# A change to a kernel

A Trainium2 kernel in raw Bass. Each change is traced through the code before it is run; then its result is given, and at the end why.

## The inputs

From the reference program:

~~~python
D_MODEL = 1024
BATCH = 1
SEQ = 1024
DEPTH = 2
MEM_LEN = 256
N_EVEN = (DEPTH + 1) // 2
N_ODD = DEPTH // 2
EPS = 1e-6
NEG = -1e30
Q_BLOCK = 128
HY_WIDTH = D_MODEL // 2
HY_ORDER = 2
HY_EMB = 33
HY_BANDS = (HY_EMB - 1) // 2
HY_FILT_HIDDEN = 64
HY_CONV = 3
HY_DECAY_TARGET = 1e-2
HY_FAST_PCT = 0.3
HY_SLOW_PCT = 1.5
HY_FILT_STD = 0.02
DIFF_WIDTH = D_MODEL // 2
DIFF_HEADS = 4
DIFF_HEAD_DIM = DIFF_WIDTH // DIFF_HEADS // 2
E_IN = 3 * HY_WIDTH + 3 * DIFF_WIDTH
E_MIX = HY_WIDTH + DIFF_WIDTH
WIN = 128
GQA_HEADS = 16
GQA_KV = 4
GQA_HD = 64
GQA_GROUP = GQA_HEADS // GQA_KV
O_Q = GQA_HEADS * GQA_HD
O_KV = GQA_KV * GQA_HD
O_IN = O_Q + 2 * O_KV
X_HEADS = 4
X_HD = 128
X_W = X_HEADS * X_HD
N_GROUPS = 4
EXP_PER_GROUP = 8
N_EXPERTS = N_GROUPS * EXP_PER_GROUP
TOP_K = 2
EXP_HIDDEN = 512
MOE_BLOCK = 128
kernel_name = 'hybrid_hyena_diffattn_swa_hmoe_encoder'
F32 = jnp.float32
~~~

The reference program's inputs, by name, type and shape:

~~~text
x: float32 [1, 1024, 1024]
mem: float32 [1, 256, 1024]
e_norm: float32 [1, 1024]
e_w_in: float32 [1, 1024, 3072]
e_conv_w: float32 [1, 3, 1536]
e_conv_b: float32 [1, 1536]
e_filt_w1: float32 [1, 33, 64]
e_filt_b1: float32 [1, 64]
e_filt_w2: float32 [1, 64, 64]
e_filt_b2: float32 [1, 64]
e_filt_w3: float32 [1, 64, 2048]
e_filt_freq: float32 [1, 64]
e_hy_bias: float32 [1, 2, 512]
e_lam: float32 [1, 4, 64]
e_subln: float32 [1, 128]
e_w_out: float32 [1, 1024, 1024]
o_norm: float32 [1, 1024]
o_w_in: float32 [1, 1024, 1536]
o_sink: float32 [1, 16]
o_w_out: float32 [1, 1024, 1024]
c_norm: float32 [2, 1024]
c_wq: float32 [2, 1024, 512]
c_wkv: float32 [2, 1024, 1024]
c_wo: float32 [2, 512, 1024]
f_norm: float32 [2, 1024]
f_w_grp: float32 [2, 1024, 4]
f_b_grp: float32 [2, 4]
f_w_exp: float32 [2, 1024, 32]
f_b_exp: float32 [2, 32]
f_w_gate: float32 [2, 32, 1024, 512]
f_w_up: float32 [2, 32, 1024, 512]
f_w_down: float32 [2, 32, 512, 1024]
g_mem: float32 [1024]
g_final: float32 [1024]
~~~

## The kernel

This version passes the check below. Parts that the changes do not touch are left out, as marked.

~~~python
from contextlib import ExitStack
import numpy as np
import concourse.bass as bass
from concourse import mybir
from concourse.alu_op_type import AluOpType as ALU
ACT = mybir.ActivationFunctionType
F32 = mybir.dt.float32
I32 = mybir.dt.int32
U32 = mybir.dt.uint32
AX_X = mybir.AxisListType.X
P = 128
S = 1024
D = 1024
NB = S // P
KC = D // P
BANK = 512
# ... lines 17 to 19 left out
M_LEN = 256
XH = 4
NE = 32
# ... lines 23 to 30 left out
HT0 = X0 + NB * D
MT0 = HT0 + KC * S
ID0 = MT0 + KC * S
ST0 = ID0 + P
# ... lines 35 to 39 left out
class Steps:
    def __init__(self, sem):
        self.sem, self.k, self.i, self.per = sem, 0, None, 0
    def enter(self, i, per):
        self.i, self.per, self.k0 = i, per, self.k
    def leave(self, trips):
        assert self.k - self.k0 == self.per, (self.k - self.k0, self.per)
        self.k, self.i = self.k0 + trips * self.per, None
    def tick(self):
        self.k += 1
        return 1
# ... lines 51 to 53 left out
class Core:
    def __init__(self, nc, stack):
        self.nc = nc
        self.A = stack.enter_context(nc.sbuf_tensor("sbuf", [P, TOTAL], F32))
        self.PS = stack.enter_context(nc.psum_tensor("psum", [P, 8 * BANK], F32))
        self.pool_dma = iter([stack.enter_context(nc.semaphore(f"pool_dma{n}")) for n in range(31)])
    def a(self, at, n, p0=0, p1=P):
        return self.A[p0:p1, at:at + n]
    def dyn(self, at, n, p0=0, p1=P):
        return self.A[p0:p1, bass.ds(at, n)]
    def bank(self, b, n=BANK, p0=0, p1=P, at=0):
        return self.PS[p0:p1, b * BANK + at:b * BANK + at + n]
    def ident(self, n=P):
        return self.A[0:n, ID0:ID0 + n]
# ... lines 68 to 73 left out
    def sem(self, name):
        s = self.stack.enter_context(self.nc.semaphore(f"{self.name}_{name}"))
        self.sems.append(s)
        return s
# ... lines 78 to 100 left out
def norm_transpose(nc, m, name, gain, src, dst, nblk, stats=True, h_dram=None):
# ... lines 102 to 104 left out
    sq0 = W0 + 2 * D
    with Phase(nc, name) as ph:
# ... lines 107 to 110 left out
        with ph.block() as block:
# ... lines 112 to 125 left out
            def _(act):
                if stats:
                    for b in range(nblk):
                        if b >= 2:
                            act.wait_ge(squared, b - 1)
                        nc.scalar.activation(m.a(sq0 + (b % 2) * D, D), m.a(src + b * D, D), ACT.Square,
                                             accum_out=m.a(ST0 + b, 1)).then_inc(squared, 1)
# ... lines 133 to 172 left out
def project_add(nc, m, name, w, nfc, reload=None, gain=None, h_dram=None, router=None):
    ww = W0
    sq0 = W0 + nfc * D
# ... lines 176 to 178 left out
    with Phase(nc, name) as ph:
        w_in = [ph.sem(f"w_in{c}") for c in range(nfc)]
# ... lines 181 to 184 left out
        with ph.block() as block:
# ... lines 186 to 287 left out
            def _(act):
# ... lines 289 to 298 left out
                for blk in range(NB):
# ... lines 300 to 302 left out
                    nc.scalar.activation(m.a(sq0 + (blk % 2) * D, D), m.a(X0 + blk * D, D), ACT.Square,
                                         accum_out=m.a(ST0 + blk, 1)).then_inc(squared, 1)
# ... lines 305 to 312 left out
FQ = 2 * 2 * 4 * P
def filter_taps(nc, m, d):
# ... lines 315 to 319 left out
    v0 = w20 + P
    w30 = v0 + 8
    dec0 = w30 + 4 * HW
    with Phase(nc, "taps") as ph:
# ... lines 324 to 327 left out
        with ph.block() as block:
# ... lines 329 to 342 left out
            def _(pe):
# ... lines 344 to 354 left out
                for o in range(2):
                    for j in range(8):
                        for q in range(2):
# ... lines 358 to 360 left out
                            at = a20 + 2 * P * (j % 4) + j // 4
# ... lines 362 to 407 left out
def filter_spectrum(nc, m, d, o, k_dram):
# ... lines 409 to 412 left out
    with Phase(nc, f"spectrum{o}") as ph:
        f_in = [ph.sem("f_in0"), ph.sem("f_in1")]
        dft, odd, k_ok = ph.sem("dft"), ph.sem("odd"), ph.sem("k_ok")
# ... lines 416 to 469 left out
def hyena_project(nc, m, d):
    w0 = U0 + 12 * S
# ... lines 472 to 474 left out
    with Phase(nc, "hyproj") as ph:
        cw_in = ph.sem("cw_in")
        w_in = [ph.sem("w_in0"), ph.sem("w_in1")]
        summed, copied, conved, dve_s = ph.sem("summed"), ph.sem("copied"), ph.sem("conved"), ph.sem("dve")
        with ph.block() as block:
            @block.sync
            def _(sp):
# ... lines 482 to 487 left out
                with sp.Fori(0, 6) as i:
                    for s in range(2):
                        sp.wait_ge(summed, 2 * i + s + 1)
                        sp.dma_start(m.a(w0 + s * KC * P, KC * P).rearrange("p (c n) -> p c n", c=KC),
                                     w_ap[:, :, bass.ds((2 * i + s) * P, P)]).then_inc(w_in[s], 16)
            @block.tensor
            def _(pe):
                pe.sem_inc(summed, 2)
                with pe.Fori(0, 6) as i:
                    for s in range(2):
                        pe.wait_ge(w_in[s], 16 * i + 16)
# ... lines 499 to 506 left out
            def _(act):
                act.sem_inc(copied, 2)
                with act.Fori(0, 6) as i:
                    for s in range(2):
                        act.wait_ge(summed, 2 * i + s + 3)
                        act.wait_ge(conved, 2 * i + s + 1)
                        nc.scalar.activation(m.a(raw0 + s * S, S), m.bank(2 * s, S),
                                             ACT.Copy).then_inc(copied, 1)
            @block.vector
            def _(dve):
                dve.sem_inc(conved, 2)
                dve.wait_ge(cw_in, 64)
                st = Steps(dve_s)
                with dve.Fori(0, 6) as i:
                    st.enter(i, 4)
                    for s in range(2):
# ... lines 523 to 525 left out
                        nc.vector.tensor_scalar(m.dyn(U0 + b * S, S), m.a(raw0 + s * S, S), tap(1), tap(3),
                                                ALU.mult, ALU.add).then_inc(dve_s, st.tick())
                        dve.wait_ge(dve_s, st.n)
                        left = m.dyn(U0 + b * S + 1, S - 1)
                        nc.vector.scalar_tensor_tensor(out=left, in0=m.a(raw0 + s * S, S - 1),
                                                       scalar=tap(0), in1=left, op0=ALU.mult,
                                                       op1=ALU.add).then_inc(dve_s, st.tick())
                        dve.wait_ge(dve_s, st.n)
                        right = m.dyn(U0 + b * S, S - 1)
                        nc.vector.scalar_tensor_tensor(out=right, in0=m.a(raw0 + s * S + 1, S - 1),
                                                       scalar=tap(2), in1=right, op0=ALU.mult,
                                                       op1=ALU.add).then_inc(conved, 1)
                    st.leave(6)
def long_conv(nc, m, d, o, k_dram):
# ... lines 540 to 545 left out
    pr0 = HT0
    f0, k0 = X0, X0 + 2 * FQ
    g0 = MT0
    with Phase(nc, f"conv{o}") as ph:
# ... lines 550 to 554 left out
        xs_ok, y_ok, inv, gated, dve_s = ph.sem("xs_ok"), ph.sem("y_ok"), ph.sem("inv"), ph.sem("gated"), ph.sem("dve")
        with ph.block() as block:
            @block.sync
            def _(sp):
# ... lines 559 to 561 left out
                with sp.Fori(0, QT_N // 2) as i:
                    for s in range(2):
# ... lines 564 to 567 left out
                        sp.dma_start(m.a(k0 + s * FQ, FQ), k_dram[bass.ds(4 * o + 2 * i + s, 1), :, :]
                                     .rearrange("a p n -> (a p) n")).then_inc(k_in[s], 16)
            @block.gpsimd
            def _(pool):
                for q in range(QT_N):
                    if q >= 2:
                        pool.wait_ge(inv, q - 1)
                    pool.dma_start(m.a(g0 + (q % 2) * FQ, FQ), d["c_idft"][q]).then_inc(g_in[q % 2], 16)
            @block.tensor
            def _(pe):
                pe.sem_inc(dft, 2)
                for j in range(8):
                    for c in range(4):
                        at = U0 + c * S + 2 * P * (j % 4) + j // 4
                        t = nc.tensor.transpose(m.bank(j, P, at=c * P), m.A[:, at:at + 2 * P - 1:2],
                                                m.ident())
                    t.then_inc(turned, 1)
                pe.wait_ge(time_ok, 8)
                with pe.Fori(0, QT_N // 2) as i:
# ... lines 587 to 597 left out
                for q in range(QT_N):
# ... lines 599 to 608 left out
                    t.then_inc(inv, 1)
            @block.scalar
            def _(act):
                for j in range(8):
                    act.wait_ge(turned, j + 1)
                    nc.scalar.activation(m.a(zt0 + j * HW, HW), m.bank(j), ACT.Copy).then_inc(time_ok, 1)
                with act.Fori(0, QT_N // 2) as i:
                    for s in range(2):
                        act.wait_ge(dft, 2 * i + s + 3)
                        act.wait_ge(xs_ok, 2 * i + s + 2)
                        odd_sums = m.bank(4 * s, 4 * BANK).rearrange("p (a b n) -> p a b n", a=2, b=2)
                        nc.scalar.activation(m.a(odd0, 2 * HW).rearrange("p (a n) -> p a n", a=2),
                                             odd_sums[:, :, 1, :], ACT.Copy).then_inc(odd, 1)
            @block.vector
            def _(dve):
                dve.sem_inc(xs_ok, 2)
                dve.sem_inc(y_ok, 2)
                st = Steps(dve_s)
                with dve.Fori(0, QT_N // 2) as i:
                    st.enter(i, 14)
                    for s in range(2):
                        dve.wait_ge(odd, 2 * i + s + 1)
                        even = m.bank(4 * s, 4 * BANK).rearrange("p (a b n) -> p a b n", a=2, b=2)[:, :, 0, :]
                        odd_c = m.a(odd0, 2 * HW).rearrange("p (a n) -> p a n", a=2)
                        x = m.a(xs0, FQ).rearrange("p (a b n) -> p a b n", a=2, b=2)
                        nc.vector.tensor_tensor(x[:, :, 0, :], even, odd_c, ALU.add).then_inc(dve_s, st.tick())
# ... lines 635 to 639 left out
                        kc, ks = m.a(k0 + s * FQ, 2 * HW), m.a(k0 + s * FQ + 2 * HW, 2 * HW)
# ... lines 641 to 650 left out
                        nc.vector.tensor_tensor(tb, xc, xs, ALU.add).then_inc(dve_s, st.tick())
                        dve.wait_ge(dve_s, st.n)
                        y = m.a(t0, FQ).rearrange("p (a b n) -> p a b n", a=2, b=2)
                        pr = m.dyn(pr0 + (2 * i + s) * FQ, FQ).rearrange("p (a b n) -> p a b n", a=2, b=2)
                        nc.vector.tensor_tensor(pr[:, :, 0, :], y[:, :, 0, :], y[:, :, 1, :], ALU.add)
                        nc.vector.tensor_tensor(pr[:, :, 1, :], y[:, :, 0, :], y[:, :, 1, :],
                                                ALU.subtract).then_inc(y_ok, 1)
                    st.leave(QT_N // 2)
                dve.wait_ge(b_in, 16)
                dve.wait_ge(inv, QT_N)
                for c in range(4):
                    for par in range(2):
                        at = c * S + par
                        z = m.A[:, U0 + at:U0 + at + S - 1:2]
                        g = m.A[:, U0 + (4 * o + 4) * S + at:U0 + (4 * o + 4) * S + at + S - 1:2]
                        to = z if o == 0 else m.A[:, MT0 + at:MT0 + at + S - 1:2]
                        tmp = m.a(t0 + (par * 2) * HW, HW)
                        nc.vector.scalar_tensor_tensor(out=tmp, in0=z, scalar=m.a(bias0 + c, 1),
                                                       in1=m.bank(2 * c + par), op0=ALU.mult,
                                                       op1=ALU.add).then_inc(dve_s, st.tick())
                        dve.wait_ge(dve_s, st.n)
                        nc.vector.tensor_tensor(to, tmp, g, ALU.mult).then_inc(gated, 1)
def diff_attention(nc, m, d, y_dram):
    DW = 3 * 512
    w0 = W0
    q0 = w0 + 3 * KC * P
    k0, vt0, v0 = q0 + S, q0 + 2 * S, q0 + 3 * S
    mh0 = v0 + S
    MHN = 2 * S - P
    e0 = mh0 + MHN
    at0 = e0 + 4 * S
    oa0 = at0 + 2 * S
    sub0 = oa0 + S
    l0 = sub0 + P
    sm0 = l0 + 384
    sq0 = sm0 + 32
    zero0 = sq0 + P
    assert zero0 + D <= TOTAL
    lam_init = 0.8 - 0.6 * float(np.exp(-0.3 * 0))
    SCALE = 64 ** -0.5
    w_ap = d["e_w_in"][0].rearrange("(c p) n -> p c n", p=P)
# ... lines 692 to 699 stand in the diff
        pv, o_ok, var_ok, rooted = ph.sem("pv"), ph.sem("o_ok"), ph.sem("var_ok"), ph.sem("rooted")
        normed, o_turned, mixed = ph.sem("normed"), ph.sem("o_turned"), ph.sem("mixed")
        passed = ph.sem("passed")
        zeroed, cleared = ph.sem("zeroed"), ph.pool_dma(m)
        with ph.block() as block:
            @block.gpsimd
            def _(pool):
                first = 2 * S // P
                nc.gpsimd.memset(m.a(zero0, D), 0.0).then_inc(zeroed, 1)
                pool.wait_ge(zeroed, 1)
                with pool.Fori(first, NBLK) as j:
                    pool.dma_start(y_dram[bass.ds(j * P, P), :], m.a(zero0, D)).then_inc(cleared, 16)
                pool.wait_ge(cleared, 16 * (NBLK - first))
            @block.sync
            def _(sp):
                sp.dma_start(m.a(l0, 256), row(d["e_lam"][0].rearrange("a n -> (a n)"))).then_inc(loaded, 16)
                sp.dma_start(m.a(sub0, P), row(d["e_subln"][0])).then_inc(loaded, 16)
# ... lines 717 to 810 stand in the diff
                def tick(x):
                    x.then_inc(dve_s, st.tick())
                    dve.wait_ge(dve_s, st.n)
                dve.sem_inc(maxed, 2)
                dve.wait_ge(loaded, 48)
                nc.vector.tensor_tensor(m.a(l0, 64), m.a(l0, 64), m.a(l0 + 64, 64), ALU.mult)
                tick(nc.vector.tensor_tensor(m.a(l0 + 128, 64), m.a(l0 + 128, 64), m.a(l0 + 192, 64), ALU.mult))
                nc.vector.reduce_sum(m.a(l0 + 368, 1), m.a(l0, 64), AX_X)
                nc.vector.reduce_sum(m.a(l0 + 369, 1), m.a(l0 + 128, 64), AX_X).then_inc(lam_s, 1)
                dve.wait_ge(lam_e, 1)
                neg_lam = m.a(l0 + 372, 1)
# ... lines 822 to 855 stand in the diff
                    dve.wait_ge(rooted, i + 1)
                    tick(nc.vector.reciprocal(m.a(ST0 + 24, NB), m.a(ST0 + 24, NB)))
                    for u in range(NB):
                        o = m.a(oa0 + u * P, P)
                        x = nc.vector.scalar_tensor_tensor(out=o, in0=o, scalar=m.a(ST0 + 24 + u, 1),
# ... lines 861 to 867 stand in the diff
    w0 = W0
    q0 = w0 + NT * KC * P
    k0 = q0 + HG * S
    v0 = k0 + S
    mh0 = v0 + S
    e0 = mh0 + 2 * HG * WINW
    pt0 = e0 + 2 * 8 * WINW
    oa0 = pt0 + 2 * 2 * WINW
    sk0 = oa0 + 2 * 4 * P
    sm0 = sk0 + 32
    assert sm0 + 128 <= TOTAL, sm0 + 128 - TOTAL
    SCALE = HD ** -0.5
    w_ap = d["o_w_in"][0].rearrange("(c p) n -> p c n", p=P)
    STEPS = 2 * HG
    def keys(u):
        return max(u - 1, 0), min(u + 1, NB - 1)
    with Phase(nc, "gqa") as ph:
        loaded = ph.sem("loaded")
        w_in = [ph.sem(f"w_in{t}") for t in range(NT)]
        proj = [ph.sem(f"proj{t}") for t in range(NT)]
        qkv_ok, v_turned, v_ok = ph.sem("qkv_ok"), ph.sem("v_turned"), ph.sem("v_ok")
        dve_s, scored, maxed, neg_ok = ph.sem("dve"), ph.sem("scored"), ph.sem("maxed"), ph.sem("neg_ok")
        exped, p_turned, pt_ok, pv = ph.sem("exped"), ph.sem("p_turned"), ph.sem("pt_ok"), ph.sem("pv")
        o_ok, o_turned, mixed, sink_e = ph.sem("o_ok"), ph.sem("o_turned"), ph.sem("mixed"), ph.sem("sink_e")
        passed = ph.sem("passed")
        vt = q0
        with ph.block() as block:
            @block.sync
            def _(sp):
                sp.dma_start(m.a(sk0, 16), row(d["o_sink"][0])).then_inc(loaded, 16)
                sp.dma_start(m.a(mh0, 2 * HG * WINW), d["c_window"]).then_inc(loaded, 16)
                with sp.Fori(0, 2) as i:
                    for t in (5, 4, 0, 1, 2, 3):
                        sp.wait_ge(proj[t], i + 1)
                        if t < HG:
                            for g in range(2):
                                sp.dma_start(m.a(w0 + t * KC * P, KC * P)
                                             .rearrange("p (c n) -> p c n", c=KC)[:, :, 64 * g:64 * g + 64],
                                             w_ap[:, :, bass.ds(i * 512 + g * 256 + t * 64, 64)])\
                                    .then_inc(w_in[t], 16)
                        else:
                            sp.dma_start(m.a(w0 + t * KC * P, KC * P).rearrange("p (c n) -> p c n", c=KC),
                                         w_ap[:, :, bass.ds(i * P + 1024 + (t - 4) * 256, P)])\
                                .then_inc(w_in[t], 16)
            @block.tensor
            def _(pe):
                for t in range(NT):
                    pe.sem_inc(proj[t], 1)
                with pe.Fori(0, 2) as i:
                    def project(t, b):
                        pe.wait_ge(w_in[t], (32 if t < HG else 16) * (i + 1))
                        for h in range(2):
                            for c in range(KC):
                                x = nc.tensor.matmul(m.bank(b + h), m.a(w0 + (t * KC + c) * P, P),
                                                     m.a(HT0 + c * S + h * BANK, BANK),
                                                     start=(c == 0), stop=(c == KC - 1))
                        x.then_inc(proj[t], 1)
                    pe.wait_ge(mixed, 8 * i + 1)
                    project(5, 0)
                    project(4, 2)
                    project(0, 4)
                    project(1, 6)
                    pe.wait_ge(qkv_ok, 6 * i + 1)
                    for j in range(NB):
                        x = nc.tensor.transpose(m.bank(0, P, at=j * P), m.a(vt + j * P, P), m.ident())
                    x.then_inc(v_turned, 1)
                    pe.wait_ge(qkv_ok, 6 * i + 2)
                    project(2, 2)
                    pe.wait_ge(v_ok, i + 1)
                    project(3, 0)
                    pe.wait_ge(qkv_ok, 6 * i + 6)
                    def scores(n):
                        j, u0 = n // 2, 4 * (n % 2)
                        for u in range(u0, u0 + 4):
                            a, z = keys(u)
                            for s in range(2):
                                pe.wait_ge(maxed, 64 * i + 8 * n + 2 * (u - u0) + s + 1)
                                nc.tensor.matmul(m.bank(2 * (u % 2) + s, (z - a + 1) * P),
                                                 m.a(q0 + j * S + u * P, P, 64 * s, 64 * s + 64),
                                                 m.a(k0 + a * P, (z - a + 1) * P, 64 * s, 64 * s + 64),
                                                 start=True, stop=True).then_inc(scored, 1)
                    def turn_probs(n, u, s):
                        a, z = keys(u)
                        k = 8 * n + 2 * (u % 4) + s
                        pe.wait_ge(exped, 64 * i + k + 1)
                        pe.wait_ge(pt_ok, 64 * i + k + 1)
                        for b in range(z - a + 1):
                            x = nc.tensor.transpose(
                                m.bank(4 + s, P, at=b * P),
                                m.a(e0 + (n % 2) * 8 * WINW + (2 * (u % 4) + s) * WINW + b * P, P),
                                m.ident())
                        x.then_inc(p_turned, 1)
                    def weigh(n, u, s):
# ... lines 961 to 963 left out
                        if k % 8 == 0:
                            pe.wait_ge(o_ok, 8 * i + n + 1)
                        for b in range(z - a + 1):
                            x = nc.tensor.matmul(
                                m.bank(6, HD, at=(u % 4) * P + s * HD),
                                m.a(pt0 + ((u % 2) * 2 + s) * WINW + b * P, P),
                                m.a(v0 + (a + b) * P + s * HD, HD),
                                start=(b == 0), stop=(b == z - a))
                        x.then_inc(pv, 1)
# ... lines 973 to 980 left out
                    def turn_outputs(n):
                        pe.wait_ge(o_ok, 8 * i + n + 2)
                        pe.wait_ge(mixed, 8 * i + n + 1)
                        for u in range(4):
                            x = nc.tensor.transpose(m.bank(7, P, at=u * P),
                                                    m.a(oa0 + (n % 2) * 4 * P + u * P, P), m.ident())
                        x.then_inc(o_turned, 1)
                    scores(0)
                    for n in range(STEPS):
                        if n + 1 < STEPS:
                            scores(n + 1)
                        outputs(n)
                        if n >= 1:
                            turn_outputs(n - 1)
                    turn_outputs(STEPS - 1)
            @block.scalar
            def _(act):
                act.sem_inc(mixed, 1)
                act.sem_inc(pt_ok, 2)
                with act.Fori(0, 2) as i:
                    act.wait_ge(proj[5], i + 2)
                    nc.scalar.activation(m.a(vt, S), m.bank(0, S), ACT.Copy).then_inc(qkv_ok, 1)
                    act.wait_ge(proj[4], i + 2)
                    nc.scalar.activation(m.a(k0, S), m.bank(2, S), ACT.Copy).then_inc(qkv_ok, 1)
                    act.wait_ge(v_turned, i + 1)
                    nc.scalar.activation(m.a(v0, S), m.bank(0, S), ACT.Copy).then_inc(v_ok, 1)
                    for t, b in ((0, 4), (1, 6), (2, 2), (3, 0)):
                        act.wait_ge(proj[t], i + 2)
                        nc.scalar.activation(m.a(q0 + t * S, S), m.bank(b, S), ACT.Copy).then_inc(qkv_ok, 1)
                    def exps(n):
                        act.wait_ge(neg_ok, 8 * i + n + 1)
                        u0 = 4 * (n % 2)
                        c = sm0 + 64 * (n % 2)
                        nc.scalar.activation(m.a(c + 24, 8), m.a(c + 24, 8), ACT.Exp).then_inc(sink_e, 1)
                        for u in range(u0, u0 + 4):
                            a, z = keys(u)
                            for s in range(2):
                                k = 2 * (u - u0) + s
                                e = m.a(e0 + (n % 2) * 8 * WINW + k * WINW, (z - a + 1) * P)
                                nc.scalar.activation(e, e, ACT.Exp, bias=m.a(c + 8 + k, 1), scale=SCALE,
                                                     accum_out=m.a(c + 16 + k, 1)).then_inc(exped, 1)
                    def moves(n):
                        u0 = 4 * (n % 2)
                        for u in range(u0, u0 + 4):
                            a, z = keys(u)
                            for s in range(2):
                                k = 8 * n + 2 * (u - u0) + s
                                act.wait_ge(p_turned, 64 * i + k + 1)
                                nc.scalar.activation(m.a(pt0 + ((u % 2) * 2 + s) * WINW, (z - a + 1) * P),
                                                     m.bank(4 + s, (z - a + 1) * P),
                                                     ACT.Copy).then_inc(pt_ok, 1)
                    def mix(n):
                        act.wait_ge(o_turned, 8 * i + n + 1)
                        nc.scalar.activation(m.dyn(MT0 + i * 4 * S + (n // 2) * S + (n % 2) * BANK, BANK),
                                             m.bank(7), ACT.Copy).then_inc(mixed, 1)
# ... lines 1036 to 1044 left out
            def _(dve):
                st = Steps(dve_s)
                def tick(x):
                    x.then_inc(dve_s, st.tick())
                    dve.wait_ge(dve_s, st.n)
                dve.sem_inc(maxed, 4)
                dve.sem_inc(o_ok, 1)
                dve.wait_ge(loaded, 32)
                with dve.Fori(0, 2) as i:
# ... lines 1054 to 1056 left out
                    def head(n):
# ... lines 1058 to 1061 left out
                        for u in range(u0, u0 + 4):
                            a, z = keys(u)
                            for s in range(2):
                                k = 2 * (u - u0) + s
                                w = (z - a + 1) * P
                                dve.wait_ge(scored, 64 * i + 8 * n + k + 1)
                                dve.sem_inc(passed, 1)
                                nc.vector.tensor_tensor_reduce(
# ... lines 1070 to 1072 left out
                                    m.a(c + k, 1)).then_inc(maxed, 1)
                        dve.wait_ge(maxed, 64 * i + 8 * n + 8 + 4)
# ... lines 1075 to 1105 left out
def cross_attention(nc, m, d, layer):
    w0 = W0
    q0 = w0 + 6 * KC * P
    k0 = q0 + 2 * S
    v0 = k0 + 2 * M_LEN
    e0 = v0 + 2 * M_LEN
    pt0 = e0 + 2 * NB * M_LEN
    sm0 = pt0 + 2 * S
    assert sm0 + 48 <= TOTAL
    SCALE = 128 ** -0.5
    wq = d["c_wq"][layer].rearrange("(c p) n -> p c n", p=P)
    wkv = d["c_wkv"][layer].rearrange("(c p) n -> p c n", p=P)
    with Phase(nc, f"cross{layer}") as ph:
        w_in = [[ph.sem(f"w{t}_in{s}") for s in range(2)] for t in "qkv"]
        qp, kp, vp, kv_ok, q_ok = ph.sem("qp"), ph.sem("kp"), ph.sem("vp"), ph.sem("kv_ok"), ph.sem("q_ok")
        scored, neg_ok, exped, p_ok = ph.sem("scored"), ph.sem("neg_ok"), ph.sem("exped"), ph.sem("p_ok")
        p_turned, pt_ok, pv, mixed, dve_s = ph.sem("p_turned"), ph.sem("pt_ok"), ph.sem("pv"), ph.sem("mixed"), ph.sem("dve")
        with ph.block() as block:
# ... lines 1124 to 1134 left out
            def _(pe):
                def project(h):
                    s = h % 2
                    w = lambda t, c: w0 + ((3 * s + t) * KC + c) * P
                    for t in range(3):
                        pe.wait_ge(w_in[t][s], 16 * (h // 2 + 1))
                        if h >= 1 and t == 0:
                            pe.wait_ge(kv_ok, 2 * h)
                        if h >= 2 and t == 0:
                            pe.wait_ge(pt_ok, 2 * (h - 1))
                        if t == 0:
                            for b in range(2):
                                for c in range(KC):
                                    x = nc.tensor.matmul(m.bank(b), m.a(w(0, c), P),
                                                         m.a(HT0 + c * S + b * BANK, BANK),
                                                         start=(c == 0), stop=(c == KC - 1))
                            x.then_inc(qp, 1)
                        elif t == 1:
                            for c in range(KC):
                                x = nc.tensor.matmul(m.bank(6, M_LEN), m.a(w(1, c), P),
                                                     m.a(ME0 + c * M_LEN, M_LEN),
                                                     start=(c == 0), stop=(c == KC - 1))
                            x.then_inc(kp, 1)
                        else:
                            for b in range(2):
                                for c in range(KC):
                                    x = nc.tensor.matmul(m.bank(7, P, at=b * P),
                                                         m.a(ME0 + c * M_LEN + b * P, P), m.a(w(2, c), P),
                                                         start=(c == 0), stop=(c == KC - 1))
                            x.then_inc(vp, 1)
                def scores(h):
                    s = h % 2
                    pe.wait_ge(q_ok, h + 1)
                    pe.wait_ge(kv_ok, 2 * h + 1)
                    if h >= 1:
                        pe.wait_ge(mixed, h)
                    for u in range(NB):
                        x = nc.tensor.matmul(m.bank(2 + u // 2, M_LEN, at=(u % 2) * M_LEN),
                                             m.a(q0 + s * S + u * P, P), m.a(k0 + s * M_LEN, M_LEN),
                                             start=True, stop=True)
                    x.then_inc(scored, 1)
# ... lines 1176 to 1201 left out
            def _(act):
# ... lines 1203 to 1213 left out
                for h in range(XH):
# ... lines 1215 to 1217 left out
                    for u in range(NB):
                        x = nc.scalar.activation(m.a(e0 + (s * NB + u) * M_LEN, M_LEN),
                                                 m.bank(2 + u // 2, M_LEN, at=(u % 2) * M_LEN), ACT.Exp,
                                                 bias=m.a(c + 8 + u, 1), scale=SCALE,
                                                 accum_out=m.a(c + 16 + u, 1))
# ... lines 1223 to 1233 left out
                def tick(x):
                    x.then_inc(dve_s, st.tick())
                    dve.wait_ge(dve_s, st.n)
# ... lines 1237 to 1248 left out
MOE_W = W0
MOE_X = MOE_W + 2 * KC * EH
MOE_XT = MOE_X + 2 * D
MOE_HM = MOE_XT + 2 * D
MOE_HT = MOE_HM + 2 * EH
MOE_Y = MOE_HT + 2 * EH
MOE_IX = MOE_Y + 2 * D
MOE_END = MOE_IX + 2
# ... lines 1257 to 1260 left out
def route(nc, m, d, ph, block, layer, table, routed, tabled):
    at = MOE_END
# ... lines 1263 to 1314 left out
        nc.tensor.matmul(m.bank(1, 256), m.a(tri0, P), m.a(ms0, 256), start=True, stop=True)
        nc.tensor.matmul(m.bank(2, 256), m.a(one0, P), m.a(ms0, 256), start=True,
                         stop=True).then_inc(counted, 1)
# ... lines 1318 to 1323 left out
    def _(dve):
        st = Steps(dve_s)
        v = nc.vector
        def tick(x):
            x.then_inc(dve_s, st.tick())
            dve.wait_ge(dve_s, st.n)
# ... lines 1330 to 1371 left out
        tick(v.scalar_tensor_tensor(out=m.a(den0, NB), in0=m.a(ed0, NB), scalar=1.0, in1=m.a(gs0, NB),
                                    op0=ALU.add, op1=ALU.mult))
# ... lines 1374 to 1378 left out
        for b in range(1, NB + 1):
            to = cnt0 if b == NB else pre0 + b * NE
# ... lines 1381 to 1407 left out
def experts(nc, m, d, ph, block, layer, table, h_dram, y_dram, routed, tabled, outputs_in):
    WE = KC * EH
    w0 = HT0
# ... lines 1411 to 1419 left out
    w_in = [[ph.sem(f"w{t}_in{s}") for s in range(2)] for t in range(3)]
# ... lines 1421 to 1424 left out
    y_out, passed = [ph.sem("y_out0"), ph.sem("y_out1")], ph.sem("passed")
# ... lines 1426 to 1578 left out
def combine(nc, m, ph, block, y_dram, gain, out, outputs_in):
    NS = 8
    y0, sq0, h0 = MOE_W, MOE_XT, MOE_Y
# ... lines 1582 to 1598 left out
    def _(dve):
        def normalise(b):
# ... lines 1601 to 1608 left out
            to = X0 + b * D if out is not None else h0 + (b % 2) * D
# ... lines 1610 to 1626 left out
    def _(act):
        def copy(b):
            act.wait_ge(turned, b + 1)
            to = m.A[:, HT0 + b * P:HT0 + b * P + (KC - 1) * S + P]
            to = bass.AP(tensor=to.tensor, offset=to.offset, ap=[to.ap[0], [S, KC], [1, P]])
            nc.scalar.activation(to, m.bank(2 * (b % 2), D).rearrange("p (c t) -> p c t", c=KC),
                                 ACT.Copy).then_inc(copied, 1)
        for b in range(NB):
# ... lines 1635 to 1637 left out
            nc.scalar.activation(m.a(sq0 + (b % 2) * D, D), m.a(X0 + b * D, D), ACT.Square,
                                 accum_out=m.a(ST0 + b, 1)).then_inc(squared, 1)
# ... lines 1640 to 1773 left out
~~~

## The check

Each version is built for the chip and then run in the instruction-level simulator with its race detector on. The run must end, and the outputs must be finite and agree with the reference within bounds. A version can fail by a data race, a semaphore race, a deadlock, NaN or inf, wrong values, a read of memory that it has not written, or a refusal by the build. The simulator fills memory that was never written with NaN and refuses most reads of bytes that still belong to an earlier tile.

## Change 1, to the kernel above

~~~diff
--- before.py
+++ after.py
@@ -692,8 +692,9 @@
     with Phase(nc, "diff") as ph:
         loaded = ph.sem("loaded")
         w_in = [ph.sem(f"w_in{t}") for t in range(3)]
-        proj = [ph.sem(f"proj{t}") for t in range(3)]
-        qkv_ok, v_turned, v_ok = ph.sem("qkv_ok"), ph.sem("v_turned"), ph.sem("v_ok")
+        proj = [ph.sem(f"proj{t}") for t in range(2)]
+        q_ok, k_ok, v_half, vt_ok = ph.sem("q_ok"), ph.sem("k_ok"), ph.sem("v_half"), ph.sem("vt_ok")
+        v_turned, v_ok = ph.sem("v_turned"), ph.sem("v_ok")
         dve_s, lam_s, lam_e = ph.sem("dve"), ph.sem("lam_s"), ph.sem("lam_e")
         scored, maxed, neg_ok, exped = ph.sem("scored"), ph.sem("maxed"), ph.sem("neg_ok"), ph.sem("exped")
         a_ok, a_turned, at_ok = ph.sem("a_ok"), ph.sem("a_turned"), ph.sem("at_ok")
@@ -717,94 +718,138 @@
                 sp.dma_start(m.a(mh0, MHN), d["c_dist"]).then_inc(loaded, 16)
                 with sp.Fori(0, 4) as i:
                     for t in range(3):
-                        sp.wait_ge(proj[t], i + 1)
+                        if t < 2:
+                            sp.wait_ge(proj[t], i + 1)
+                        else:
+                            sp.wait_ge(v_half, 2 * i + 1)
                         sp.dma_start(m.a(w0 + t * KC * P, KC * P).rearrange("p (c n) -> p c n", c=KC),
                                      w_ap[:, :, bass.ds(i * P + DW + t * 512, P)]).then_inc(w_in[t], 16)
             @block.tensor
             def _(pe):
-                for t in range(3):
-                    pe.sem_inc(proj[t], 1)
-                with pe.Fori(0, 4) as i:
-                    for t, b in ((0, 4), (1, 6), (2, 0)):
-                        pe.wait_ge(w_in[t], 16 * i + 16)
-                        if t == 1:
-                            pe.wait_ge(mixed, i + 1)
-                        for h in range(2):
-                            for c in range(KC):
-                                x = nc.tensor.matmul(m.bank(b + h), m.a(w0 + (t * KC + c) * P, P),
-                                                     m.a(HT0 + c * S + h * BANK, BANK),
-                                                     start=(c == 0), stop=(c == KC - 1))
-                        x.then_inc(proj[t], 1)
-                    pe.wait_ge(qkv_ok, 3 * i + 3)
+                for t in (*proj, v_half):
+                    pe.sem_inc(t, 1)
+                def project(t, bank, h):
+                    for c in range(KC):
+                        x = nc.tensor.matmul(m.bank(bank + h), m.a(w0 + (t * KC + c) * P, P),
+                                             m.a(HT0 + c * S + h * BANK, BANK),
+                                             start=(c == 0), stop=(c == KC - 1))
+                    return x
+                def queries(i):
+                    pe.wait_ge(w_in[0], 16 * i + 16)
+                    project(0, 4, 0)
+                    project(0, 4, 1).then_inc(proj[0], 1)
+                def scores(i, u, s):
+                    pe.wait_ge(maxed, 16 * i + 2 * u + s + 1)
+                    for h in range(2):
+                        x = nc.tensor.matmul(m.bank(2 * s + h), m.a(q0 + u * P, P, 64 * s, 64 * s + 64),
+                                             m.a(k0 + h * BANK, BANK, 64 * s, 64 * s + 64),
+                                             start=True, stop=True)
+                    x.then_inc(scored, 1)
+                def pair(i):
+                    pe.wait_ge(w_in[1], 16 * i + 16)
+                    pe.wait_ge(o_ok, 8 * i + 1)
+                    project(1, 6, 0)
+                    project(1, 6, 1).then_inc(proj[1], 1)
+                    pe.wait_ge(w_in[2], 16 * i + 16)
+                    pe.wait_ge(q_ok, i + 1)
+                    project(2, 4, 0).then_inc(v_half, 1)
+                    pe.wait_ge(k_ok, i + 1)
+                    pe.wait_ge(mixed, i + 1)
+                    scores(i, 0, 0)
+                    scores(i, 0, 1)
+                    x = project(2, 4, 1)
+                    x.then_inc(v_half, 1)
+                    scores(i, 1, 0)
+                    scores(i, 1, 1)
+                    pe.wait_ge(vt_ok, 2 * i + 2)
                     for j in range(NB):
-                        x = nc.tensor.transpose(m.bank(2, P, at=j * P), m.a(vt0 + j * P, P), m.ident())
+                        x = nc.tensor.transpose(m.bank(6, P, at=j * P), m.a(vt0 + j * P, P), m.ident())
                     x.then_inc(v_turned, 1)
-                    pe.wait_ge(v_ok, i + 1)
-                    def scores(u):
-                        for s in range(2):
-                            pe.wait_ge(maxed, 16 * i + 2 * u + s + 1)
-                            for h in range(2):
-                                x = nc.tensor.matmul(m.bank(2 * s + h), m.a(q0 + u * P, P, 64 * s, 64 * s + 64),
-                                                     m.a(k0 + h * BANK, BANK, 64 * s, 64 * s + 64),
-                                                     start=True, stop=True)
-                            x.then_inc(scored, 1)
-                    scores(0)
-                    for u in range(NB + 1):
-                        if u >= 1:
-                            pe.wait_ge(a_ok, 8 * i + u)
-                            for j in range(NB):
-                                x = nc.tensor.transpose(m.bank(4, P, at=j * P),
-                                                        m.a(e0 + ((u - 1) % 2) * 2 * S + j * P, P), m.ident())
-                            x.then_inc(a_turned, 1)
+                    for u in range(1, NB + 1):
                         if u < NB - 1:
-                            scores(u + 1)
-                        if u >= 1:
-                            pe.wait_ge(at_ok, 8 * i + u)
-                            pe.wait_ge(o_ok, 8 * i + u)
-                            for j in range(NB):
-                                x = nc.tensor.matmul(m.bank(6, P),
-                                                     m.a(at0 + ((u - 1) % 2) * S + j * P, P),
-                                                     m.a(v0 + j * P, P), start=(j == 0), stop=(j == NB - 1))
-                            x.then_inc(pv, 1)
+                            scores(i, u + 1, 0)
+                        pe.wait_ge(a_ok, 8 * i + u)
+                        for j in range(NB):
+                            x = nc.tensor.transpose(m.bank(4, P, at=j * P),
+                                                    m.a(e0 + ((u - 1) % 2) * 2 * S + j * P, P), m.ident())
+                        x.then_inc(a_turned, 1)
+                        if u < NB - 1:
+                            scores(i, u + 1, 1)
+                        if u == 1:
+                            pe.wait_ge(v_ok, i + 1)
+                        pe.wait_ge(at_ok, 8 * i + u)
+                        pe.wait_ge(o_ok, 8 * i + u)
+                        for j in range(NB):
+                            x = nc.tensor.matmul(m.bank(6, P),
+                                                 m.a(at0 + ((u - 1) % 2) * S + j * P, P),
+                                                 m.a(v0 + j * P, P), start=(j == 0), stop=(j == NB - 1))
+                        x.then_inc(pv, 1)
+                def turn_outputs(i):
                     pe.wait_ge(normed, i + 1)
+                    pe.wait_ge(maxed, 16 * i + 18)
                     for u in range(NB):
-                        x = nc.tensor.transpose(m.bank(6, P, at=u * P), m.a(oa0 + u * P, P), m.ident())
+                        x = nc.tensor.transpose(m.bank(2, P, at=u * P), m.a(oa0 + u * P, P), m.ident())
                     x.then_inc(o_turned, 1)
+                queries(0)
+                with pe.Fori(0, 3) as i:
+                    pair(i)
+                    queries(i + 1)
+                    turn_outputs(i)
+                pair(3)
+                turn_outputs(3)
             @block.scalar
             def _(act):
                 act.wait_ge(lam_s, 1)
                 nc.scalar.activation(m.a(l0 + 370, 2), m.a(l0 + 368, 2), ACT.Exp).then_inc(lam_e, 1)
                 act.sem_inc(mixed, 1)
                 act.sem_inc(o_ok, 1)
-                with act.Fori(0, 4) as i:
-                    for t, b, to in ((0, 4, q0), (1, 6, k0), (2, 0, vt0)):
-                        act.wait_ge(proj[t], i + 2)
-                        nc.scalar.activation(m.a(to, S), m.bank(b, S), ACT.Copy).then_inc(qkv_ok, 1)
+                def queries(i):
+                    act.wait_ge(proj[0], i + 2)
+                    nc.scalar.activation(m.a(q0, S), m.bank(4, S), ACT.Copy).then_inc(q_ok, 1)
+                def values(i, h):
+                    act.wait_ge(v_half, 2 * i + h + 2)
+                    nc.scalar.activation(m.a(vt0 + h * BANK, BANK), m.bank(4 + h), ACT.Copy).then_inc(vt_ok, 1)
+                def exps(i, u):
+                    for s in range(2):
+                        e = m.a(e0 + (2 * (u % 2) + s) * S, S)
+                        c = sm0 + 16 * (u % 2) + s
+                        act.wait_ge(neg_ok, 16 * i + 2 * u + s + 1)
+                        nc.scalar.activation(e, e, ACT.Exp, bias=m.a(c + 2, 1), scale=SCALE,
+                                             accum_out=m.a(c + 4, 1)).then_inc(exped, 1)
+                def pair(i):
+                    act.wait_ge(proj[1], i + 2)
+                    nc.scalar.activation(m.a(k0, S), m.bank(6, S), ACT.Copy).then_inc(k_ok, 1)
+                    values(i, 0)
+                    exps(i, 0)
+                    values(i, 1)
                     act.wait_ge(v_turned, i + 1)
-                    nc.scalar.activation(m.a(v0, S), m.bank(2, S), ACT.Copy).then_inc(v_ok, 1)
-                    for u in range(NB + 1):
+                    nc.scalar.activation(m.a(v0, S), m.bank(6, S), ACT.Copy).then_inc(v_ok, 1)
+                    for u in range(1, NB + 1):
                         if u < NB:
-                            for s in range(2):
-                                e = m.a(e0 + (2 * (u % 2) + s) * S, S)
-                                c = sm0 + 16 * (u % 2) + s
-                                act.wait_ge(neg_ok, 16 * i + 2 * u + s + 1)
-                                nc.scalar.activation(e, e, ACT.Exp, bias=m.a(c + 2, 1), scale=SCALE,
-                                                     accum_out=m.a(c + 4, 1)).then_inc(exped, 1)
-                        if u >= 1:
-                            act.wait_ge(a_turned, 8 * i + u)
-                            nc.scalar.activation(m.a(at0 + ((u - 1) % 2) * S, S), m.bank(4, S),
-                                                 ACT.Copy).then_inc(at_ok, 1)
-                            act.wait_ge(pv, 8 * i + u)
-                            act.wait_ge(o_ok, 8 * i + u)
-                            nc.scalar.activation(m.a(sq0, P), m.bank(6, P), ACT.Square,
-                                                 accum_out=m.a(ST0 + 16 + u - 1, 1))
-                            nc.scalar.activation(m.a(oa0 + (u - 1) * P, P), m.bank(6, P),
-                                                 ACT.Copy).then_inc(o_ok, 1)
+                            exps(i, u)
+                        act.wait_ge(a_turned, 8 * i + u)
+                        nc.scalar.activation(m.a(at0 + ((u - 1) % 2) * S, S), m.bank(4, S),
+                                             ACT.Copy).then_inc(at_ok, 1)
+                        act.wait_ge(pv, 8 * i + u)
+                        act.wait_ge(o_ok, 8 * i + u)
+                        inv = m.a(sm0 + 16 * ((u - 1) % 2) + 6, 1)
+                        nc.scalar.activation(m.a(sq0, P), m.bank(6, P), ACT.Square, scale=inv,
+                                             accum_out=m.a(ST0 + 16 + u - 1, 1))
+                        nc.scalar.activation(m.a(oa0 + (u - 1) * P, P), m.bank(6, P),
+                                             ACT.Copy, scale=inv).then_inc(o_ok, 1)
                     act.wait_ge(var_ok, i + 1)
                     nc.scalar.activation(m.a(ST0 + 24, NB), m.a(ST0 + 24, NB), ACT.Sqrt).then_inc(rooted, 1)
+                def turned_outputs(i):
                     act.wait_ge(o_turned, i + 1)
-                    nc.scalar.activation(m.dyn(MT0 + 4 * S + i * S, S), m.bank(6, S),
+                    nc.scalar.activation(m.dyn(MT0 + 4 * S + i * S, S), m.bank(2, S),
                                          ACT.Copy).then_inc(mixed, 1)
+                queries(0)
+                with act.Fori(0, 3) as i:
+                    pair(i)
+                    queries(i + 1)
+                    turned_outputs(i)
+                pair(3)
+                turned_outputs(3)
             @block.vector
             def _(dve):
                 st = Steps(dve_s)
@@ -822,34 +867,39 @@
                 nc.vector.tensor_scalar(m.a(sub0, P), m.a(sub0, P), 1.0 - lam_init, None, ALU.mult)
                 tick(nc.vector.tensor_tensor(neg_lam, m.a(l0 + 371, 1), m.a(l0 + 370, 1), ALU.subtract))
                 tick(nc.vector.tensor_scalar(neg_lam, neg_lam, -lam_init, None, ALU.add))
-                with dve.Fori(0, 4) as i:
-                    st.enter(i, 1 + 8 * 2 + 1 + 1)
+                def scores(i, u):
+                    for s in range(2):
+                        c = sm0 + 16 * (u % 2) + s
+                        dve.wait_ge(scored, 16 * i + 2 * u + s + 1)
+                        if s == 0 and u >= 2:
+                            dve.wait_ge(a_turned, 8 * i + u - 1)
+                        dve.sem_inc(passed, 1)
+                        nc.vector.tensor_tensor_reduce(
+                            m.a(e0 + (2 * (u % 2) + s) * S, S), m.a(mh0 + (NB - 1 - u) * P, S),
+                            m.bank(2 * s, S), 1.0, -3.0e38, ALU.add, ALU.max,
+                            m.a(c, 1)).then_inc(maxed, 1)
+                        dve.wait_ge(maxed, 16 * i + 2 * u + s + 3)
+                        nc.vector.tensor_scalar(m.a(c + 2, 1), m.a(c, 1), -SCALE, None,
+                                                ALU.mult).then_inc(neg_ok, 1)
+                def difference(i, u):
+                    c = sm0 + 16 * (u % 2)
+                    ea = e0 + 2 * (u % 2) * S
+                    dve.wait_ge(exped, 16 * i + 2 * u + 2)
+                    if u >= 2:
+                        dve.wait_ge(o_ok, 8 * i + u)
+                    tick(nc.vector.reciprocal(m.a(c + 6, 2), m.a(c + 4, 2)))
+                    tick(nc.vector.tensor_scalar(m.a(c + 8, 1), m.a(c + 7, 1), m.a(c + 4, 1), neg_lam,
+                                                 ALU.mult, ALU.mult))
+                    nc.vector.scalar_tensor_tensor(out=m.a(ea, S), in0=m.a(ea + S, S),
+                                                   scalar=m.a(c + 8, 1), in1=m.a(ea, S),
+                                                   op0=ALU.mult, op1=ALU.add).then_inc(a_ok, 1)
+                def pair(i):
                     tick(nc.vector.tensor_scalar(m.a(mh0, MHN), m.a(mh0, MHN), 0.25, None, ALU.mult))
-                    for u in range(NB + 1):
+                    scores(i, 0)
+                    for u in range(1, NB + 1):
                         if u < NB:
-                            for s in range(2):
-                                c = sm0 + 16 * (u % 2) + s
-                                dve.wait_ge(scored, 16 * i + 2 * u + s + 1)
-                                if s == 0 and u >= 2:
-                                    dve.wait_ge(a_turned, 8 * i + u - 1)
-                                dve.sem_inc(passed, 1)
-                                nc.vector.tensor_tensor_reduce(
-                                    m.a(e0 + (2 * (u % 2) + s) * S, S), m.a(mh0 + (NB - 1 - u) * P, S),
-                                    m.bank(2 * s, S), 1.0, -3.0e38, ALU.add, ALU.max,
-                                    m.a(c, 1)).then_inc(maxed, 1)
-                                dve.wait_ge(maxed, 16 * i + 2 * u + s + 3)
-                                nc.vector.tensor_scalar(m.a(c + 2, 1), m.a(c, 1), -SCALE, None,
-                                                        ALU.mult).then_inc(neg_ok, 1)
-                        if u >= 1:
-                            c = sm0 + 16 * ((u - 1) % 2)
-                            ea = e0 + 2 * ((u - 1) % 2) * S
-                            dve.wait_ge(exped, 16 * i + 2 * u)
-                            tick(nc.vector.reciprocal(m.a(c + 6, 2), m.a(c + 4, 2)))
-                            tick(nc.vector.tensor_scalar(m.a(ea + S, S), m.a(ea + S, S), m.a(c + 7, 1),
-                                                         neg_lam, ALU.mult, ALU.mult))
-                            nc.vector.scalar_tensor_tensor(out=m.a(ea, S), in0=m.a(ea, S),
-                                                           scalar=m.a(c + 6, 1), in1=m.a(ea + S, S),
-                                                           op0=ALU.mult, op1=ALU.add).then_inc(a_ok, 1)
+                            scores(i, u)
+                        difference(i, u - 1)
                     dve.wait_ge(o_ok, 8 * i + 9)
                     nc.vector.tensor_scalar(m.a(ST0 + 24, NB), m.a(ST0 + 16, NB), 1.0 / P, EPS,
                                             ALU.mult, ALU.add).then_inc(var_ok, 1)
@@ -861,7 +911,11 @@
                                                            in1=m.a(sub0, P), op0=ALU.mult, op1=ALU.mult)
                     x.then_inc(normed, 1)
                     tick(nc.vector.memset(m.a(sm0 + 31, 1), 0.0))
-                    st.leave(4)
+                with dve.Fori(0, 3) as i:
+                    st.enter(i, 1 + NB * 2 + 1 + 1)
+                    pair(i)
+                    st.leave(3)
+                pair(3)
 def window_attention(nc, m, d):
     HD, HG, WINW = 64, 4, 3 * P
     NT = HG + 2
~~~

### Trace

1. The hunks, in order.
   - Semaphores: `proj` shrinks to 2. `qkv_ok` is replaced by `q_ok`, `k_ok`, `v_half` and `vt_ok`.
   - SP: the load of weight 2 waits on `v_half` instead of `proj[2]`.
   - PE: q goes to banks 4-5, k to 6-7, v to 4-5 in halves. Scores stay in 0-3, the v transpose moves to 6-7, and output transposes move to 2-3. Queries for the next pair run ahead of `turn_outputs`; the loop has 3 trips plus a peeled `pair(3)`.
   - ACT: the same reordering, and `scale=inv` on the Square and Copy of bank 6.
   - DVE: `scores` and `difference` are split. The difference uses the ratio in `c + 8`, and `o_ok` guards the reuse of `c + 6`.
   - DVE loop: 3 trips, then `pair(3)`.

2. Semaphore names and preset values. PE presets `(*proj, v_half)` to 1. SP waits `v_half` at `2 * i + 1`: 1, 3, 5, 7. Each pair adds 2, so trip 1 needs 3, meaning both halves of pair 0 have consumed weight 2. ACT `values` waits `2 * i + h + 2`: 2 and 3 for pair 0, 8 and 9 for pair 3. The final value is 9. `proj[0]` is 2 after `queries(0)` and 5 after `queries(3)`; ACT waits `i + 2`, so 5 for the last. No printed line of `diff_attention` still uses `proj[2]` or `qkv_ok`. Each count closes.

3. Does the peeled last DVE trip keep `dve_s` right? One pair ticks once for `mh0`, 2 × 8 in `difference`, once for the reciprocal and once for the memset: 19. `st.enter(i, 1 + NB * 2 + 1 + 1)` is 19, and `st.leave(3)` sets k to k0 + 57 with `i = None`. The getter `n` is among the omitted lines, but `long_conv` ticks after `leave` in the same way, with its count based on k. For pair 3 this gives k0 + 57 + 1 onward, the value really reached.

4. Banks 4-5. `queries(i)` writes them and ACT copies both, incrementing `q_ok`. PE waits `q_ok` at `i + 1` before `project(2, 4, 0)`. While ACT reads bank 4 in `values(i, 0)`, PE may write bank 5: different banks, which the Trainium skill's PSUM page allows to run together. The attention transposes into 4-5 follow `vt_ok` at `2 * i + 2`, so both halves are copied. The u+1 transposes follow PE's wait on `at_ok` at `8 * i + u`, and `queries(i + 1)` follows `at_ok` at `8 * i + 8`. Every overwrite has a wait.

5. Banks 6-7. `project(1, ...)` waits `o_ok` at `8 * i + 1`: 1 is preset for i=0, and 9 for i=1 comes after the eighth Copy of pair 0. The v transpose comes after `k_ok`, so the k copy has left. The first pv write has `if u == 1: pe.wait_ge(v_ok, i + 1)`. Later pv writes wait `o_ok` at `8 * i + u`, after both ACT readers of the previous block, since the Copy follows the Square on one FIFO engine. Closed.

6. Banks 0-3. Score k = 16i+2u+s waits `maxed` ≥ k+1. With a preset of 2 this means reduction k-2 is done, the last reader of the same s. `turn_outputs(i)` writes banks 2-3 after `maxed` at `16 * i + 18`, all 16 reductions of the pair. `scores(i+1, 0, 1)` comes after `mixed` at `i + 2`, which follows ACT's copy of bank 2-3. No conflict.

7. SBUF reuse by the early queries. Can ACT overwrite `q0` while scores still read it? ACT waits `proj[0]` at `i + 3`, attached to a matmul behind every score of pair i; the Trainium skill's tensor page says matmuls complete in program order. `k0`, `vt0` and `v0` are likewise rewritten behind later PE increments. `oa0` is rewritten only after ACT's own `o_turned` wait.

8. Could the new order deadlock? In pair 0, PE issues scores 0 and 1, v half 1, then score 2 on `maxed` 3 and score 3 on `maxed` 4. DVE then runs reductions 0 and 1. ACT does k, v half 0, the exps on `neg_ok` 1 and 2, then v half 1, giving `vt_ok` 2. DVE then does `scores(0, 1)` and `difference(0, 0)`, giving `a_ok` 1. PE at u=1 has score 4 on `maxed` 5, which reduction 2 supplies. DVE's reduction 4 waits `a_turned` 1, which PE issues before score 5. At u=2, PE's score 6 needs `maxed` 7, which reduction 4 supplies.
   At DVE's u=3, `difference(2)` waits `o_ok` 2, made by ACT in its u=1, which needs only pv 1. At u=8 no scores remain, and `a_ok` 8 comes from `difference(7)`. Across the boundary PE does queries, then output transposes; ACT does `queries(i + 1)`, then `turned_outputs(i)`, the same order. DVE's norm needs `rooted`, which ACT issues before its queries. The chain advances.

9. The small columns. For slot 0 the fields are max c, c+1; bias c+2, c+3; sums c+4, c+5; reciprocals c+6, c+7; ratio c+8. Slot 1 starts at +16 and ends at +24, below the scratch at +31 and `sq0` at +32. May DVE rewrite `c + 6` while ACT still reads `inv`? `difference(u)` for u≥2 waits `o_ok` at `8 * i + u`; block u-2 sets it to 8i+u with its Copy. The new pair starts after `o_ok` 8i+9. ACT's first read of `inv` follows pv, a_turned, a_ok and the ticked reciprocal. May exps rewrite c+4 too early? They wait on `neg_ok` of u, after the ticked reads of u-2.

10. The `e0` buffers. The difference writes `ea` from `ea + S` and `ea`, both full-partition SBUF inputs in one quadrant. Reductions at u≥2 wait `a_turned` at `8 * i + u - 1`, and u=0,1 of the next pair follow `o_ok` 8i+9. PE reads `((u - 1) % 2) * 2 * S`, the same slot.

11. Arithmetic. The block is e0 + e1·(−λ·s0/s1), and ACT's 1/s0 gives e0/s0 − λ·e1/s1, the old value. Square with `scale=inv` sums the normalised squares, so EPS keeps its weight. The sums start from a maximum term of 1, so they stay within about 1 to 1024 and the ratio is finite.

12. Is `scale=inv` legal? The Trainium skill's ScalarE page gives scale as an immediate or a [128,1] per-partition pointer, and adding and multiplying by a constant as engine work. `inv` is [P, 1] fp32, and Copy takes no pointer bias here. `m.dyn` with i=3 has a constant offset, MT0 + 7·S; `bass.ds` on a constant names the same slice.

13. Nothing found leads to a failure. The riskiest new access is ACT's late read of `inv`, closed by `dve.wait_ge(o_ok, 8 * i + u)`; next is the output transpose in banks 2-3, closed by `maxed` at `16 * i + 18` and by `mixed`. A residual doubt is the builder's handling of the Copy scale. The forecast is a pass.

Verdict before the run: it passes the check (chance of passing: 86 in 100).

### Result

The version passed the check.

## Why change 1 passed

A near version deadlocked:

~~~text
DeadlockException: Deadlock detected!
simulate(): machine quiescent with 6 timeline(s) still parked — deadlock:
  The program has branches, so an instruction said to be still to come may never run.
  Core 0: SP is stuck at I-10555 (FusedRegOps, just before kernel.py:722): diff_proj2 (Sem182) is 1 and must be >= 2. Everything found on this core that adds to it has run; PE I-1039 (EventSemaphore, just before kernel.py:730) is the last in program order.
[cut]
~~~

From that version to this one:

~~~diff
--- before.py
+++ after.py
@@ -693,5 +693,5 @@
         loaded = ph.sem("loaded")
         w_in = [ph.sem(f"w_in{t}") for t in range(3)]
-        proj = [ph.sem(f"proj{t}") for t in range(3)]
+        proj = [ph.sem(f"proj{t}") for t in range(2)]
         q_ok, k_ok, v_half, vt_ok = ph.sem("q_ok"), ph.sem("k_ok"), ph.sem("v_half"), ph.sem("vt_ok")
         v_turned, v_ok = ph.sem("v_turned"), ph.sem("v_ok")
@@ -719,11 +719,14 @@
                 with sp.Fori(0, 4) as i:
                     for t in range(3):
-                        sp.wait_ge(proj[t], i + 1)
+                        if t < 2:
+                            sp.wait_ge(proj[t], i + 1)
+                        else:
+                            sp.wait_ge(v_half, 2 * i + 1)
                         sp.dma_start(m.a(w0 + t * KC * P, KC * P).rearrange("p (c n) -> p c n", c=KC),
                                      w_ap[:, :, bass.ds(i * P + DW + t * 512, P)]).then_inc(w_in[t], 16)
             @block.tensor
             def _(pe):
-                for t in range(3):
-                    pe.sem_inc(proj[t], 1)
+                for t in (*proj, v_half):
+                    pe.sem_inc(t, 1)
                 def project(t, bank, h):
                     for c in range(KC):
@@ -805,5 +808,5 @@
                     nc.scalar.activation(m.a(q0, S), m.bank(4, S), ACT.Copy).then_inc(q_ok, 1)
                 def values(i, h):
-                    act.wait_ge(v_half, 2 * i + h + 1)
+                    act.wait_ge(v_half, 2 * i + h + 2)
                     nc.scalar.activation(m.a(vt0 + h * BANK, BANK), m.bank(4 + h), ACT.Copy).then_inc(vt_ok, 1)
                 def exps(i, u):
~~~

The easiest place to break is the semaphore that frees the weight slot of `t == 2`. The change splits v's projection into two halves that increment `v_half`, so nothing raises a third `proj` any more. SP's refill must therefore count halves. `sp.wait_ge(v_half, 2 * i + 1)` asks for 1, 3, 5, 7; PE presets 1 and each pair adds 2, so trip 1 starts after both halves of pair 0 have read the weights.

In the near version SP still ran `sp.wait_ge(proj[t], i + 1)` for all three t. Its message says `diff_proj2` "is 1 and must be >= 2", and that everything found that adds to it has run, the last being PE's I-1039. That is the preset alone, met by trip 0 and short for trip 1.

The same edit presets `v_half` through `(*proj, v_half)` and raises ACT's wait from `2 * i + h + 1` to `2 * i + h + 2`. With the preset, the old value would let ACT's copy pass one half early. The rule, from the code: a wait's target must count the preset plus all the increments up to and including those that the awaited work makes.

The trace in hindsight. Step 2 decided it: it counted `v_half` as 1, 3, 5, 7 for SP, 2 to 9 for ACT, with a final value of 9, and these recount correctly. Steps 4 to 10 close the bank and buffer reuse with printed waits.

Step 11 is right in "they stay within about 1 to 1024": the row maximum is taken after the `mh0` term is added and the same biased scores are exponentiated, so the largest term is about 1 and 1024 keys bound the sum; this recounts as right, so no number falls. 

Step 3 rested on the omitted getter `n`; the pass settles that count for this run. It also settles step 13's doubt about the Copy scale for the build and the simulator; a chip was not run.

To carry over. When a projection is split into parts that signal a new semaphore, recount every wait on the old one, the weight reload included, as preset plus increments per trip, and shift the consumer's target when a preset is added.
